# A change to a kernel

A Trainium2 kernel in Tile. Each change is traced through the code before it is run; then its result is given, and at the end why.

## The inputs

From the reference program:

~~~python
D_MODEL = 2048
BATCH = 1
SEQ = 512
DEPTH = 1
DEC_BATCH = 8
DEC_SEQ = 1
PAST_LEN = 4096
PAGE_SIZE = 128
MIX_WIDTH = D_MODEL
DN_WIDTH = MIX_WIDTH // 2
DN_HEADS = 8
DN_HEAD_DIM = DN_WIDTH // DN_HEADS
CONV_W = 4
CHUNK = 64
POOL_WIDTH = MIX_WIDTH - DN_WIDTH
POOL_WINDOWS = (2, 4, 8, 16)
N_POOL_GROUPS = len(POOL_WINDOWS)
POOL_GROUP = POOL_WIDTH // N_POOL_GROUPS
POOL_BUF = max(POOL_WINDOWS) - 1
D_FF = -(-8 * D_MODEL // (3 * 256)) * 256
IN_COLS = 4 * DN_WIDTH + 2 * DN_HEADS + POOL_WIDTH
EPS = 1e-6
kernel_name = "hymba_gdn_pool_decoder_step"
_drawn_inputs = setup_inputs
def setup_inputs(seed: int = 0) -> dict:
    key = jax.random.key(seed)
    ks = jax.random.split(key, 20)
    f32 = jnp.float32
    def nrm(k, shape, scale):
        return jax.random.normal(k, shape, f32) * scale
    x_prompt = nrm(ks[0], (BATCH, SEQ, D_MODEL), 1.0)
    x_sample = nrm(ks[1], (DEC_BATCH, DEC_SEQ, D_MODEL), 1.0)
    state_delta = nrm(ks[2], (DEPTH, DEC_BATCH, DN_HEADS, DN_HEAD_DIM, DN_HEAD_DIM), DN_HEAD_DIM ** -0.5)
    state_conv = nrm(ks[3], (DEPTH, DEC_BATCH, CONV_W - 1, 3 * DN_WIDTH), 1.0)
    state_pool = nrm(ks[4], (DEPTH, DEC_BATCH, POOL_BUF, POOL_WIDTH), 1.0)
    norm_mix = 1.0 + nrm(ks[5], (DEPTH, D_MODEL), 0.02)
    w_in = nrm(ks[6], (DEPTH, D_MODEL, IN_COLS), D_MODEL ** -0.5)
    conv_w = nrm(ks[7], (DEPTH, CONV_W, 3 * DN_WIDTH), CONV_W ** -0.5)
    a_log = jnp.log(jax.random.uniform(ks[8], (DEPTH, DN_HEADS), f32, 1.0, 16.0))
    dt = jnp.exp(jax.random.uniform(ks[9], (DEPTH, DN_HEADS), f32, math.log(1e-3), math.log(1e-1)))
    dt_bias = dt + jnp.log(-jnp.expm1(-dt))
    dn_norm = 1.0 + nrm(ks[10], (DEPTH, DN_HEAD_DIM), 0.02)
    w_pool = nrm(ks[11], (DEPTH, N_POOL_GROUPS, POOL_GROUP, POOL_GROUP), POOL_GROUP ** -0.5)
    pool_scale = 1.0 + nrm(ks[12], (DEPTH, POOL_WIDTH), 0.1)
    w_out = nrm(ks[13], (DEPTH, MIX_WIDTH, D_MODEL), (2 * DEPTH * MIX_WIDTH) ** -0.5)
    norm_ffn = 1.0 + nrm(ks[14], (DEPTH, D_MODEL), 0.02)
    w_gate_up = nrm(ks[15], (DEPTH, D_MODEL, 2 * D_FF), D_MODEL ** -0.5)
    w_down = nrm(ks[16], (DEPTH, D_FF, D_MODEL), (2 * DEPTH * D_FF) ** -0.5)
    norm_final = 1.0 + nrm(ks[17], (D_MODEL,), 0.02)
    return {"x_prompt": x_prompt, "x_sample": x_sample,
            "state_delta": state_delta, "state_conv": state_conv, "state_pool": state_pool,
            "norm_mix": norm_mix, "w_in": w_in, "conv_w": conv_w, "a_log": a_log,
            "dt_bias": dt_bias, "dn_norm": dn_norm, "w_pool": w_pool, "pool_scale": pool_scale,
            "w_out": w_out, "norm_ffn": norm_ffn, "w_gate_up": w_gate_up, "w_down": w_down,
            "norm_final": norm_final}
def setup_inputs(seed=0):
    import zlib
    import numpy as np
    out = dict(_drawn_inputs(seed))
    spreads = {}
    factors = {'dn_norm': 8.0, 'norm_ffn': 5.457, 'norm_final': 2.816}
    for name, (base, spread) in spreads.items():
        noise = np.random.default_rng([zlib.crc32(name.encode()), seed]).standard_normal(out[name].shape)
        drawn = base * np.exp(spread * noise) if base else spread * noise
        out[name] = __import__('jax').numpy.asarray(drawn.astype(out[name].dtype))
    for name, factor in factors.items():
        out[name] = (out[name] * factor).astype(out[name].dtype)
    return out
~~~

## The kernel

This version passes the check below. Parts that the changes do not touch are left out, as marked.

~~~python
from contextlib import ExitStack
import concourse.bass as bass
import concourse.tile as tile
from concourse import mybir
from concourse._compat import with_exitstack
from concourse.masks import make_identity
F32 = mybir.dt.float32
F32R = mybir.dt.float32r
I32 = mybir.dt.int32
AF = mybir.ActivationFunctionType
ALU = mybir.AluOpType
AX = mybir.AxisListType
PSUM = bass.MemoryType.PSUM
DRAM = bass.MemoryType.DRAM
P = 128
D = 2048
KT = D // P
NB = 8
SEQ = 512
NTOK = NB + SEQ
H = 8
NCH = 4
FF = 5632
FT = FF // P
EPS = 1e-6
POOLBUF = 15
# ... lines 27 to 35 stand in the diff
    "qts": 1, "fq": 2, "aq": 1, "vs": 1, "R": 2, "W": 2, "S": 2, "so": 2, "ro": 2, "s0": 2, "s2": 1, "kd": 4, "st": 2,
}
SKEW = 3
AHEAD = 2000
class Weave:
    def __init__(self):
        self.tracks, self.wait, self.now = ([], []), [0, 0], 0
    def add(self, task, track=0, delay=0):
        self.tracks[track].append((task, self.now + delay))
    def step(self):
        self.now += 1
        for i, tasks in enumerate(self.tracks):
            self.wait[i] -= 1
            while tasks and self.wait[i] <= 0 and self.now >= tasks[0][1]:
                n = next(tasks[0][0], None)
                if n is None:
                    tasks.pop(0)
                else:
                    self.wait[i] = n
    def finish(self, track):
        while self.tracks[track]:
            self.step()
@with_exitstack
def decoder_kernel(ctx, tc, x_prompt, x_sample, state_delta, state_conv, state_pool, norm_mix, w_in,
                   conv_w, a_log, dt_bias, dn_norm, w_pool, pool_scale, w_out, norm_ffn, w_gate_up,
                   w_down, norm_final, y_prompt, y_sample, nd_prompt, nc_prompt, np_prompt,
                   nd_sample, nc_sample, np_sample):
    nc = tc.nc
    te, act, dve, pool, sp = nc.tensor, nc.scalar, nc.vector, nc.gpsimd, nc.sync
    const = ctx.enter_context(tc.tile_pool(name="const", bufs=1))
    dram = ctx.enter_context(tc.tile_pool(name="dram", bufs=1, space=DRAM))
    ps_mm = ctx.enter_context(tc.tile_pool(name="ps_mm", bufs=3, space=PSUM))
    ps_dn = ctx.enter_context(tc.tile_pool(name="ps_dn", bufs=5, space=PSUM))
    wpl = ctx.enter_context(tc.tile_pool(name="wpl", bufs=3))
    xs_ = ExitStack()
    xpl = xs_.enter_context(tc.tile_pool(name="xpl", bufs=1))
    mpl = ctx.enter_context(tc.tile_pool(name="mpl", bufs=1, side="right"))
    c1s = ExitStack()
    c1 = c1s.enter_context(tc.tile_pool(name="c1", bufs=1, side="right"))
    def pst():
        return ps_dn.tile([P, 512], F32, tag="dn", name="dn")
# ... lines 77 to 81 left out
    pool.affine_select(out=triu, in_=ones, compare_op=ALU.is_ge, fill=0.0, base=0,
                       pattern=[[1, P]], channel_multiplier=-1)
    stril = c1.tile([P, P], F32, name="stril")
    pool.affine_select(out=stril, in_=ones, compare_op=ALU.is_gt, fill=0.0, base=0,
# ... lines 86 to 88 left out
    pool.affine_select(out=mneg, in_=mneg, compare_op=ALU.is_ge, fill=-30000.0, base=0,
                       pattern=[[1, P]], channel_multiplier=-1)
    striu = c1.tile([P, P], F32, name="striu")
    pool.affine_select(out=striu, in_=ones, compare_op=ALU.is_gt, fill=0.0, base=0,
# ... lines 93 to 95 left out
    for q in range(4):
        r = slice(32 * q, 32 * q + 32)
# ... lines 98 to 103 left out
    xh = xpl.tile([P, KT, NTOK], F32R, name="xh")
    xl = xpl.tile([P, KT, NTOK], F32R, name="xl")
    mixa = mpl.tile([P, 8, NTOK], F32, name="mixa")
    mixb = mpl.tile([P, 8, NTOK], F32, name="mixb")
    mix = [mixa[:, k, :] for k in range(8)] + [mixb[:, k, :] for k in range(8)]
    xhk = [xh[:, k, :] for k in range(KT)]
    xlk = [xl[:, k, :] for k in range(KT)]
    xs_d = dram.tile([KT, P, NTOK], F32, name="xs_d")
    h_d = dram.tile([KT, P, NTOK], F32, name="h_d")
    a_d = dram.tile([FP, P, 8, HALF], F32, name="a_d")
    weave = Weave()
    def granule(view, k0, n, mcols, parts=None):
        raw = wpl.tile([P, HG * P], F32, tag="raw", name="raw")
        hi = wpl.tile([P, HG * P], F32R, tag="hi", name="hi")
        lo = wpl.tile([P, HG * P], F32R, tag="lo", name="lo")
        f = n * mcols
        def load():
            sp.dma_start(raw[:, :f].rearrange("p (k c) -> p k c", k=n), view[:, k0:k0 + n, :])
        def cut(eng):
            if eng is act:
                act.copy(hi[:, :f], raw[:, :f])
            else:
                dve.tensor_tensor(lo[:, :f], raw[:, :f], hi[:, :f].bitcast(F32), op=ALU.subtract)
        if parts is None:
            with tc.high_priority(offset=AHEAD):
                load()
                cut(act)
                cut(dve)
        else:
            parts.append((load, cut))
        return (hi[:, :f].rearrange("p (k c) -> p k c", k=n),
                lo[:, :f].rearrange("p (k c) -> p k c", k=n))
    def weights(view, K, parts=None):
        ng = -(-K // HG)
# ... lines 138 to 140 left out
        for n in sizes:
            hi, lo = granule(view, k0, n, P, parts)
            for j in range(n):
                out.append((hi[:, j, :], lo[:, j, :]))
# ... lines 145 to 148 left out
    def step(acc, w, hi, lo, ci, k):
        c0, c1 = CHUNKS[ci]
        wh, wl = w[k]
        te.matmul(acc[ci], wh, hi[k][:, c0:c1], start=(k == 0), stop=False)
        te.matmul(acc[ci], wh, lo[k][:, c0:c1], start=False, stop=False)
        te.matmul(acc[ci], wl, hi[k][:, c0:c1], start=False, stop=(k == len(w) - 1))
    def product(w, hi, lo, evict, acc=None, done=0, skew=SKEW):
        K = len(w)
        acc = acc or accumulators()
        def finish(ci):
            with tc.high_priority(offset=AHEAD):
                evict(ci, *CHUNKS[ci], acc[ci])
        for i in range(K + skew):
            if i < K:
                if i >= done:
                    step(acc, w, hi, lo, 0, i)
                if i == K - 1:
                    finish(0)
            if i >= skew:
                step(acc, w, hi, lo, 1, i - skew)
                if i < K + skew - 1:
                    weave.step()
        finish(1)
        weave.step()
    def split(hi, lo, src):
        act.copy(hi, src)
        dve.tensor_tensor(lo, src, hi.bitcast(F32), op=ALU.subtract)
    def pow_mhalf(out, src):
        n = src.shape[0]
        pool.tensor_tensor(out, src, mhalf[:n, :src.shape[1]], op=ALU.pow)
# ... lines 179 to 202 left out
    with tc.tile_pool(name="ph0", bufs=2) as ph0, tc.high_priority(offset=10 * AHEAD), tc.manual_schedule():
# ... lines 204 to 212 left out
        def square_sums(ti, eng, cols=slice(0, D), j=0):
            src, out = xts[ti][:, cols], ss0[:, 2 * ti + j:2 * ti + j + 1]
            sq = ph0.tile([P, D], mybir.dt.bfloat16, name=f"sq{j}", bufs=1)[:, :src.shape[1]]
# ... lines 216 to 231 left out
        def rows(ti, pb):
            dve.tensor_copy(rb[:, span(ti)], pb[:, :P])
        class Block:
# ... lines 235 to 240 left out
            def turn(self):
                self.pt = pt = pst()
                for kk in range(4):
                    k = 4 * self.kg + kk
                    te.transpose(pt[:, kk * P:(kk + 1) * P], xts[self.ti][:, k * P:(k + 1) * P], ident)
# ... lines 246 to 270 left out
        for load, cut in parts[:3]:
# ... lines 272 to 287 left out
        def first(ci, k0, k1):
            for k in range(k0, k1):
                step(acc_first, w_first, xhk, xlk, ci, k)
        def second(ci, k0, k1):
            for k in range(k0, k1):
                step(acc_second, w_second, xhk, xlk, ci, k)
# ... lines 294 to 426 left out
    HB = H * NB
# ... lines 428 to 430 left out
    with ExitStack() as p1:
        p1.enter_context(tc.manual_schedule(engines={mybir.EngineType.PE}))
        gt = p1.enter_context(tc.tile_pool(name="gt", bufs=1))
        d1 = p1.enter_context(tc.tile_pool(name="d1", bufs=1))
        def d1tile(tag, shape, name, dtype=F32):
# ... lines 436 to 650 left out
        def keys(h):
            kT, nn = mixb[:, h % 4, 0:SEQ], mixb[:, 4 + h % 4, 0:SEQ]
            kd = kds[h] = d1tile("kd", [P, SEQ], "kd")
            _, dm = decay(h)
# ... lines 655 to 702 left out
        def delta(h, qT, vT):
# ... lines 704 to 751 left out
            S = None
            for c in range(NCH):
# ... lines 754 to 770 left out
                S2 = d1tile("S", [P, P], "S")
# ... lines 772 to 777 left out
                S = S2
# ... lines 779 to 798 left out
        def sample_norms():
# ... lines 800 to 809 left out
            sq = take(192).rearrange("p (a h b) -> p a h b", a=3, h=H)
# ... lines 811 to 835 left out
        def sample_out():
# ... lines 837 to 840 left out
            ks, qs, t1, us = take(HB), take(HB), take(HB), take(HB)
# ... lines 842 to 868 left out
        def conv_out():
            for half in range(2):
                pt = pst()
                te.transpose(pt[:96, 0:P], ccs[:, 4 * half:4 * half + 4, :].rearrange("p b t -> p (b t)"), ident)
                st = d1tile("st", [P, P], "st")
# ... lines 874 to 880 left out
            st = d1tile("st", [P, P], "st")
# ... lines 882 to 889 left out
        def pool_tile(t, operands):
# ... lines 891 to 895 left out
            def evict(ci, c0, c1, acc):
# ... lines 897 to 899 left out
                else:
                    act.copy(pe0[:, 15 + 256:15 + 512], acc)
# ... lines 902 to 905 left out
            while d < win:
                lo = 15 - (win - 2 * d)
                nxt = d1tile("g3", [P, 528], "pes")
                dve.tensor_tensor(nxt[:, lo:527], cur[:, lo:527], cur[:, lo - d:527 - d], op=ALU.add)
# ... lines 910 to 912 left out
            pw = d1tile("s2", [P, NTOK], "pw")
            dve.scalar_tensor_tensor(pw[:, NB:NTOK], cur[:, 15:527], 1.0 / win, pe0[:, 15:527],
                                     op0=ALU.mult, op1=ALU.subtract)
            dve.tensor_tensor(pw[:, 0:NB], spv[:, :, t], pcs[:, :, t], op=ALU.add)
            dve.scalar_tensor_tensor(pw[:, 0:NB], pw[:, 0:NB], 1.0 / win, pcs[:, :, t],
                                     op0=ALU.mult, op1=ALU.subtract)
            hi, lo = operands(t)
            split(hi, lo, pw)
        def pool_mix(gi, dh, dl):
            hi, lo = granule(wpv[:, gi], 0, 2, 256)
            yield 1
            for mo in range(2):
                w = [(hi[:, k, mo * P:(mo + 1) * P], lo[:, k, mo * P:(mo + 1) * P]) for k in range(2)]
                m = 8 + 2 * gi + mo
                for ci, (c0, c1) in enumerate(CHUNKS):
                    acc = {ci: pst()[:, :c1 - c0]}
                    for k in range(2):
                        step(acc, w, dh, dl, ci, k)
                    with tc.high_priority(offset=AHEAD):
                        act.activation(mix[m][:, c0:c1], acc[ci], AF.Copy, scale=pscale(m - 8))
                    yield 1
        def pool_out():
            pt = pst()
            te.transpose(pt[:64, 0:P], pcs.rearrange("p b t -> p (b t)"), ident)
            st = d1tile("st", [P, P], "st")
            dve.tensor_copy(st[:64, :], pt[:64, 0:P])
            for b in range(NB):
                act.dma_start(np_sample[0, b, 14, :].rearrange("(t p) -> t p", p=P), st[8 * b:8 * b + 8, :])
# ... lines 941 to 943 left out
            st = d1tile("st", [P, P], "st")
            dve.tensor_copy(st[:120, :], pt[:120, 0:P])
            sp.dma_start(np_prompt[0, 0].rearrange("j (t p) -> (j t) p", p=P), st[:120, :])
        def qv_tiles(h):
            utf = utfs[h % 2].rearrange("p a c j -> p (a c) j")
            for q in range(4):
                r = slice(32 * q, 32 * q + 32)
                sp.dma_start(utf[r, :, r], ud_d[h, q].rearrange("a c s j -> s (a c) j"))
# ... lines 952 to 957 left out
        for b in range(2):
            for h in range(4 * b, 4 * b + 4):
                qkv_tile(1, h, mixb[:, h % 4, 0:SEQ],
                         *{0: (w_first, acc_first, KT), 1: (w_second, acc_second, 8)}.get(h, ()))
# ... lines 962 to 976 left out
        def operands(t):
            gi = t // 2
            if gi not in splits:
                tags = ("ext", "ext") if gi == 3 else (("aq", "vs"), ("qts", "xt_"))[gi % 2]
                dh = [d1tile(x, [P, NTOK], "dh", F32R) for x in tags]
                dl = [d1tile("kd", [P, NTOK], "dl", F32R) for _ in range(2)]
# ... lines 983 to 989 left out
        order = [*range(8), 14, 15, 12, 13, 10, 11, 8, 9]
        for k in order[:14]:
            split(xhk[k], xlk[k], mix[k])
        w = weights(w_out[0].rearrange("(k p) c -> p k c", p=P)[:, :, 0:P], KT)
        w, his, los = ([x[k] for k in order] for x in (w, xhk, xlk))
        acc_out = accumulators()
        for i in range(KT + SKEW):
            if i == 14:
                weave.finish(1)
                for k in order[14:]:
                    split(xhk[k], xlk[k], mix[k])
            if i < KT:
                step(acc_out, w, his, los, 0, i)
            if i >= SKEW:
                step(acc_out, w, his, los, 1, i - SKEW)
            weave.step()
    c1s.close()
    def stacked(name, bufs=1, side="left"):
        stack = ExitStack()
        return stack, stack.enter_context(tc.tile_pool(name=name, bufs=bufs, side=side, reuse_waits="tile"))
    f12s, f12 = stacked("f12", side="right")
    def form_tiles(pool_, name):
        return tuple(pool_.tile([P, 8, HALF], F32R, name=name + x) for x in "hl")
    forms = {"B11": form_tiles(f12, "b11"), "B21": form_tiles(f12, "b21")}
    p2as, p2a = stacked("p2a", side="right")
    sqa = p2a.tile([P, NTOK], F32, name="sqa")
    rb2 = p2a.tile([P, NTOK], F32, name="rb2")
    sc0s, sc0 = stacked("sc0", side="right")
    wov = w_out[0].rearrange("(k p) c -> p k c", p=P)
    p2s, p2 = stacked("p2", 2, "right")
    def add_squares(m, c0, c1, pool_, sqa):
        if m == 0:
            act.activation(sqa[:, c0:c1], mix[m][:, c0:c1], AF.Square)
        else:
            sq = pool_.tile([P, 264], F32, tag="sq", name="sq", bufs=1)
            act.activation(sq[:, :c1 - c0], mix[m][:, c0:c1], AF.Square)
            dve.tensor_tensor(sqa[:, c0:c1], sqa[:, c0:c1], sq[:, :c1 - c0], op=ALU.add)
    def sample_state(h, hf):
        bs = slice(4 * hf, 4 * hf + 4)
# ... lines 1029 to 1040 left out
    def residual(m):
        xr = p2.tile([P, NTOK], F32, tag="xr", name="xr")
        sp.dma_start(xr, xs_d[m])
        def evict(ci, c0, c1, acc):
            dve.tensor_tensor(mix[m][:, c0:c1], acc, xr[:, c0:c1], op=ALU.add)
            add_squares(m, c0, c1, p2, sqa)
        return evict
    def scaled(m):
        act.activation(mix[m], mix[m], AF.Copy, scale=nffn(m))
    for m in range(KT - 2):
        evict = residual(m)
        if m:
            product(weights(wov[:, :, m * P:(m + 1) * P], KT), xhk, xlk, evict)
            scaled(m - 1)
        else:
            for ci, (c0, c1) in enumerate(CHUNKS):
                evict(ci, c0, c1, acc_out[ci])
        act.dma_start(h_d[m], mix[m])
        sample_state(*divmod(m, 2))
        if m in (6, 13):
            sample_state(*divmod(KT - 2 + m // 7, 2))
    wgv = w_gate_up[0].rearrange("(k p) c -> p k c", p=P)
    FORM = {"M1": ("A11", "B11"), "M2": ("A12", "B21"), "M3": ("S4", "B22"), "M4": ("A22", "T4"),
            "M5": ("S1", "T1"), "M6": ("S2", "T2"), "M7": ("S3", "T3")}
    FIRST = ("M1", "M2", "M4", "M7", "M6", "M5", "M3")
# ... lines 1066 to 1072 stand in the diff
        t = t[:, :src.shape[1] * P]
        sp.dma_start(t.rearrange("p (k c) -> p k c", c=P), src)
        return t
    def cut_raw(raw, pool_=wpl):
        n = raw.shape[1]
        hi = pool_.tile([P, HG * P], F32R, tag="hi", name="hi")[:, :n]
        lo = pool_.tile([P, HG * P], F32R, tag="lo", name="lo")[:, :n]
# ... lines 1080 to 1091 stand in the diff
        def load(self, name, t=None):
            self.raw[name] = load_raw(self.view(int(name[1]) - 1, int(name[2]) - 1), t)
        def cut(self, name, pool_=wpl):
            self.w[name] = cut_raw(self.raw[name], pool_)
        def add(self, name):
            r = self.raw
            a, b, dst, op = {"S3": ("A11", "A21", "A21", ALU.subtract), "S2": ("A22", "S3", "A22", ALU.subtract),
                             "S1": ("S2", "A11", "A11", ALU.add), "S4": ("A12", "S2", "A12", ALU.subtract)}[name]
            r[name] = r[dst]
            dve.tensor_tensor(r[name], r[a], r[b], op=op)
        def multiply(self, n):
            self.bank[n] = pst()[:, :HALF]
            passes(self.bank[n], self.w[FORM[n][0]], FORM[n][1])
        def combine(self, n):
            m1, u2, u3 = (cm[:, q, :] for q in range(3))
            b = self.bank
            if n == "M1":
                act.copy(m1, b[n])
            elif n == "M6":
# ... lines 1111 to 1113 left out
            elif n == "M5":
                self.out(1, 1, u3, b[n])
                dve.tensor_tensor(u2, u2, b[n], op=ALU.add)
            elif n == "M2":
                self.out(0, 0, m1, b[n])
            elif n == "M3":
                self.out(0, 1, u2, b[n])
        def plain(self, hook):
            w = self.w
            a, (b0, *c) = [pst()[:, :HALF] for _ in range(2)], [pst()[:, :HALF] for _ in range(3)]
            passes(a[0], w["A11"], "B11")
            passes(a[1], w["A21"], "B11")
            hook(0)
            for i in range(2):
                act.copy(cm[:, i, :], a[i])
            passes(b0, w["A12"], "B21")
            passes(c[0], w["A11"], "T1", stop=False)
            self.cut("A22")
            hook(1)
            self.out(0, 0, cm[:, 0, :], b0)
            passes(c[1], w["A21"], "T1", stop=False)
            hook(2)
            passes(c[0], w["A12"], "B22", start=False)
            b1 = pst()[:, :HALF]
            passes(b1, w["A22"], "B21")
            hook(3)
            self.out(0, 1, cm[:, 0, :], c[0])
            self.out(1, 0, cm[:, 1, :], b1)
            passes(c[1], w["A22"], "B22", start=False)
            hook(4)
            self.out(1, 1, cm[:, 1, :], c[1])
    def strassen(pairs, r21, hook, extra, order=FIRST):
        steps = [(q, n) for q in range(len(pairs)) for n in (order if q == len(pairs) - 1 else STEADY)]
        def block(i):
            return (pairs[steps[i][0]], FORM[steps[i][1]][0]) if i < len(steps) else (None, "")
        for i, (q, n) in enumerate(steps):
            j = i % 7
            hook(q, j)
            if q + 1 < len(pairs):
                swap = q + 2 == len(pairs) and order is FIRST
                name = {0: "A21", 2: "A11", 3: "A12" if swap else "A22", 4: "A22" if swap else "A12"}.get(j)
                if name:
                    pairs[q + 1].load(name, r21 if name == "A21" else None)
            (p, name), (p4, name4) = block(i + 3), block(i + 4)
            pool_ = extra if i % 4 == 0 else wpl
            if name4 in ("S1", "S2", "S3"):
                p4.add(name4)
            if name and name != "S4":
                p.cut(name, pool_)
            if name4 == "S4":
                p4.add(name4)
            pairs[q].multiply(n)
            pairs[q].combine(n)
            if name == "S4":
                p.cut(name, pool_)
    def gate_out(i, half, a, b):
        c = slice(HALF * half, HALF * half + HALF)
        dve.tensor_tensor(sg[:, i, c], a, b, op=ALU.add)
        act.activation(sg[:, i, c], sg[:, i, c], AF.Silu)
    def up_out(i, half, a, b):
        dve.tensor_tensor(quarters[:, 4 + 2 * i + half, :], a, b, op=ALU.add)
    def ffn_pair(fp, up):
        return Pair(lambda i, j: wgv[:, 8 * j:8 * j + 8, up * FF + (2 * fp + i) * P:up * FF + (2 * fp + i + 1) * P],
                    up_out if up else gate_out)
    gu = [ffn_pair(fp, up) for fp in range(FP) for up in range(2)]
# ... lines 1179 to 1191 stand in the diff
        for j, t0 in enumerate((0, P, HALF - P)):
            te.matmul(pn[:, 2 * j:2 * j + 2], sqa[:, HALF * half + t0:HALF * half + t0 + P], ones[:, 0:2],
                      start=True, stop=True)
        sv = p2a.tile([P, 3], F32, tag="sv", name="sv")
        rv = p2a.tile([P, 3], F32, tag="rv", name="rv")
        dve.tensor_scalar(sv, pn[:, 0:6].rearrange("p (j o) -> p j o", o=2)[:, :, 0], 1.0 / D, EPS,
                          op0=ALU.mult, op1=ALU.add)
        pow_mhalf(rv, sv)
        return rv
    def diagonals(rv):
        dg = p2a.tile([P, HALF], F32, tag="dg", name="dg", bufs=1)
        for j, (t0, n) in enumerate(((0, P), (P, P), (2 * P, HALF - 2 * P))):
            dve.tensor_scalar(dg[:, t0:t0 + n], ident[:, P - n:P], rv[:, j:j + 1], None, op0=ALU.mult)
        return dg
    def spread(half, dg):
        pb = pst()[:, :HALF]
        te.matmul(pb, ones, dg, start=True, stop=True)
        act.copy(rb2[:, HALF * half:HALF * half + HALF], pb)
    def part(hk, half, k0=0, k1=8):
        return (mixa, mixb)[hk][:, k0:k1, HALF * half:HALF * half + HALF]
    def normed(hk, half):
        rb = rb2[:, HALF * half:HALF * half + HALF]
        n = 3 if hk else 4
        for k0 in (0, n):
            x = part(hk, half, k0, k0 + n)
            dve.tensor_tensor(x, x, rb.rearrange("p (o c) -> p o c", o=1).broadcast_to([P, n, HALF]), op=ALU.mult)
# ... lines 1218 to 1220 left out
    def subtract(dst, a, b):
        for r in (slice(0, 4), slice(4, 8)):
            dve.tensor_tensor(dst[:, r, :], a[:, r, :], b[:, r, :], op=ALU.subtract)
    def cut_form(name, src):
        hi, lo = forms[name]
        cuts = [slice(k, k + 2) for k in range(0, 8, 2)]
        for r in cuts:
            act.copy(hi[:, r, :], src[:, r, :])
        for r in cuts:
            dve.tensor_tensor(lo[:, r, :], src[:, r, :], hi[:, r, :].bitcast(F32), op=ALU.subtract)
    last_m = (KT - 2, KT - 1)
    raw = {(m, q): load_raw(wov[:, 8 * q:8 * q + 8, m * P:(m + 1) * P]) for m in last_m for q in range(2) if (m, q) != (KT - 1, 1)}
    wo = {(m, 0): cut_raw(raw[m, 0]) for m in last_m[:1]}
    raw[KT - 1, 1] = load_raw(wov[:, 8:16, (KT - 1) * P:KT * P])
    wo[KT - 2, 1] = cut_raw(raw[KT - 2, 1])
    gu[0].load("A11")
    wo[KT - 1, 0] = cut_raw(raw[KT - 1, 0])
    gu[0].load("A21")
    wo[KT - 1, 1] = cut_raw(raw[KT - 1, 1], sc0)
    gu[0].load("A12")
    evs = {m: residual(m) for m in last_m}
    scaled(KT - 3)
    acc = {}
    def columns(m, ci, k0, k1):
        c0, c1 = CHUNKS[ci]
        if k0 == 0:
            acc[m, ci] = ps_mm.tile([P, c1 - c0], F32, tag="mm", name="mm")
        for k in range(k0, k1):
            wh, wl = (x[:, k % 8, :] for x in wo[m, k // 8])
            te.matmul(acc[m, ci], wh, xhk[k][:, c0:c1], start=k == 0, stop=False)
            te.matmul(acc[m, ci], wh, xlk[k][:, c0:c1], start=False, stop=False)
            te.matmul(acc[m, ci], wl, xhk[k][:, c0:c1], start=False, stop=k == KT - 1)
    def finish(m, ci):
        c0, c1 = CHUNKS[ci]
        evs[m](ci, c0, c1, acc[m, ci])
        act.dma_start(h_d[m][:, c0:c1], mix[m][:, c0:c1])
# ... lines 1257 to 1260 left out
    columns(KT - 2, 1, 0, 5)
    rv = roots(0)
    columns(KT - 2, 1, 5, 11)
    spread(0, diagonals(rv))
    columns(KT - 2, 1, 11, KT)
    normed(0, 0)
    gu[0].cut("A11")
    gu[0].load("A22")
    cut_form("B11", part(0, 0))
    finish(KT - 2, 1)
    columns(KT - 1, 1, 0, KT)
    gu[0].cut("A21")
    gu[1].load("A11")
    finish(KT - 1, 1)
    normed(1, 0)
    xs_.close()
    p2s.close()
# ... lines 1278 to 1284 stand in the diff
        forms[x] = form_tiles(fl, x)
    fls["T4"], fl = stacked("flT4")
    t4h = fl.tile([P, 8, HALF], F32R, name="T4h")
    g1, g2, g3 = ([pst()[:, :HALF] for _ in range(2)] for _ in range(3))
    passes(g1[0], gu[0].w["A11"], "B11")
    passes(g1[1], gu[0].w["A21"], "B11", ks=range(4))
    rv = roots(1)
    gu[0].cut("A12")
    gu[1].load("A21")
    passes(g1[1], gu[0].w["A21"], "B11", ks=range(4, 8))
    dg = diagonals(rv)
    cut_form("B21", part(1, 0))
    spread(1, dg)
    gu[0].cut("A22", sc0)
    gu[1].load("A12")
    passes(g2[0], gu[0].w["A12"], "B21")
    passes(g2[1], gu[0].w["A22"], "B21")
    for j in range(2):
        act.copy(cm[:, j, :], g1[j])
    normed(0, 1)
    subtract(part(0, 0), part(0, 1), part(0, 0))
    cut_form("T1", part(0, 0))
    for j in range(2):
        gate_out(j, 0, cm[:, j, :], g2[j])
    passes(g3[0], gu[0].w["A11"], "T1", stop=False)
    passes(g3[1], gu[0].w["A21"], "T1", stop=False)
    normed(1, 1)
    cut_form("B22", part(1, 1))
    passes(g3[0], gu[0].w["A12"], "B22", start=False)
    passes(g3[1], gu[0].w["A22"], "B22", start=False)
    gu[1].cut("A11")
    gu[1].load("A22")
    subtract(part(0, 1), part(1, 1), part(0, 1))
    gu[1].cut("A21")
    gu[2].load("A11")
    cut_form("T3", part(0, 1))
    for j in range(2):
        gate_out(j, 1, cm[:, j, :], g3[j])
    gu[1].cut("A12")
    subtract(part(1, 1), part(1, 1), part(0, 0))
    cut_form("T2", part(1, 1))
    sc0s.close()
    p2as.close()
    flls, fll = stacked("fll", side="right")
    forms["T4"] = (t4h, fll.tile([P, 8, HALF], F32R, name="T4l"))
    subtract(part(1, 0), part(1, 0), part(1, 1))
    def second(step):
        if step == 0:
            gu[2].load("A22")
            cut_form("T4", part(1, 0))
            gu[2].load("A21", fb[:, 0:1024])
        elif step == 1:
            gu[2].load("A12")
        elif step == 2:
            gu[2].cut("A11")
            gu[2].add("S3")
        elif step == 3:
            gu[2].cut("A22")
        else:
# ... lines 1344 to 1470 stand in the diff
            elif x[0] in "A-":
                p.cut(x.strip("-"))
            elif x[0] == "S":
# ... lines 1474 to 1494 stand in the diff
        clock[0] += 1
# ... lines 1496 to 1518 stand in the diff
        for j, t in enumerate(tiles):
            te.matmul(pn[:NT, 2 * j:2 * j + 2], sq2[:, NT * t:NT * t + NT], ones[:, 0:2], start=True, stop=True)
        sv = wdp.tile([P, 3], F32, tag="sv", name="sv", bufs=2)
        rv = wdp.tile([P, 3], F32, tag="rv", name="rv", bufs=2)
        dve.tensor_scalar(sv[:NT, :n], pn[:NT, 0:2 * n].rearrange("p (j o) -> p j o", o=2)[:, :, 0], 1.0 / D, EPS,
                          op0=ALU.mult, op1=ALU.add)
# ... lines 1525 to 1531 stand in the diff
                te.transpose(pt[:, kk * P:(kk + 1) * P], mix[4 * kg + kk][:, NT * t:NT * t + NT], ident)
            o = ot[:, 512 * kg:512 * (kg + 1)]
            if kg % 2 == 0:
                act.activation(o, pt, AF.Copy, scale=r)
            else:
                dve.tensor_scalar(o, pt, r, None, op0=ALU.mult)
                c = slice(512 * (kg - 1), 512 * (kg + 1))
                if t == 0:
                    sp.dma_start(y_sample.rearrange("b s d -> (b s) d")[:, c], ot[:NB, c])
                r0 = max(NT * t, NB)
                sp.dma_start(y_prompt[0][r0 - NB:NT * t + NT - NB, c], ot[r0 - NT * t:, c])
    rv = token_roots((0, 1))
    tokens(0, rv[0])
    tokens(1, rv[1])
# ... lines 1546 to 1552 stand in the diff
_OUTS = [((1, 512, 2048), 'float32'), ((8, 1, 2048), 'float32'), ((1, 1, 8, 128, 128), 'float32'),
         ((1, 1, 3, 3072), 'float32'), ((1, 1, 15, 1024), 'float32'), ((1, 8, 8, 128, 128), 'float32'),
         ((1, 8, 3, 3072), 'float32'), ((1, 8, 15, 1024), 'float32')]
def kernel(**inputs):
    import numpy as _np
    import concourse.bacc as _bacc
    import concourse.tile as _tile
    from concourse import mybir as _mybir
    from concourse.bass_utils import run_bass_kernel_spmd as _run
    nc = _bacc.Bacc("TRN2", target_bir_lowering=False, num_devices=1)
    arrays, args = {}, []
    for name in _INS:
        a = _np.ascontiguousarray(inputs[name])
        arrays[f"in_{name}_dram"] = a
        args.append(nc.dram_tensor(f"in_{name}_dram", a.shape, _mybir.dt.from_np(a.dtype), kind="ExternalInput").ap())
    for i, (shape, dtype) in enumerate(_OUTS):
        dt = _mybir.dt.from_np(_np.dtype(dtype))
        args.append(nc.dram_tensor(f"out_{i}_dram", shape, dt, kind="ExternalOutput").ap())
# ... lines 1571 to 1573 left out
    return tuple(r.results[0][f"out_{i}_dram"] for i in range(len(_OUTS)))
~~~

## The check

Each version is built for the chip and then run in the instruction-level simulator with its race detector on. The run must end, and the outputs must be finite and agree with the reference within bounds. A version can fail by a data race, a semaphore race, a deadlock, NaN or inf, wrong values, a read of memory that it has not written, or a refusal by the build. The simulator fills memory that was never written with NaN and refuses most reads of bytes that still belong to an earlier tile. Tile gives a tile its slot at its first write; tiles of one tag take their slots in the order in which the code first writes them, while other ready work may be reordered; a deadlock over slots is found when the kernel is built. The race detector takes semaphore waits and drains, with what follows from them, as order. Queue order serves between TensorE's matmuls and transposes, except in the row-tile case below; on another engine it does not order a compute instruction's write after an earlier compute instruction's read, whatever the distance. It also counts as data races, when nothing orders them, two engines on one PSUM bank and 32-partition quadrant, reads included; two matmuls from different row tiles of one tiling mode into one bank and quadrant; and two Pool instructions in which different Q7 cores both read or both write the same 16 partitions, the cores being counted from each operand's start partition. A wait on an engine's compute instruction covers its earlier compute instructions. Most reads of SBUF or PSUM bytes last written under another tensor's name are refused, padding included.

## Change 1, to the kernel above

~~~diff
--- before.py
+++ after.py
@@ -27,9 +27,7 @@
 CHUNKS = ((0, 264), (264, 520))
 HALF = NTOK // 2
 FP = FT // 2
-PF = 6
-DP = 2
-READY = (0, 0, 0, 1, 2, 3, 3)
+SIZES = (7, 7, 8)
 HG = 8
 BUFS = {
     "ext": 2, "y": 1, "ys": 2, "g3": 3, "junk": 1, "ss": 2, "rr": 2, "nb": 1, "u": 1, "tm": 2, "xt_": 1, "uu": 2,
@@ -1066,7 +1064,7 @@
     STEADY = ("M1", "M4", "M7", "M6", "M5", "M2", "M3")
     fb = mixb.rearrange("p k c -> p (k c)")
     quarters = mixa[:, 0:4, :].rearrange("p k c -> p (k c)").rearrange("p (q c) -> p q c", q=8)
-    rows = [mixa[:, 4:6, :], mixa[:, 6:8, :], mixb[:, 2:4, :], mixb[:, 4:6, :], mixb[:, 6:8, :]]
+    rows = [mix[m] for m in (4, 5, 10, 11, 12, 13, 14, 15)]
     def load_raw(src, t=None):
         if t is None:
             t = wpl.tile([P, HG * P], F32, tag="raw", name="raw")
@@ -1080,12 +1078,12 @@
         act.copy(hi, raw)
         dve.tensor_tensor(lo, raw, hi.bitcast(F32), op=ALU.subtract)
         return [x.rearrange("p (k c) -> p k c", c=P) for x in (hi, lo)]
-    def passes(acc, w, form, start=True, stop=True, ks=range(8)):
+    def passes(acc, w, form, start=True, stop=True, ks=None):
         (wh, wl), (xf, xg) = w, forms[form]
-        for k in ks:
+        for k in ks or range(wh.shape[1]):
             te.matmul(acc, wh[:, k, :], xf[:, k, :], start=start and k == 0, stop=False)
             te.matmul(acc, wh[:, k, :], xg[:, k, :], start=False, stop=False)
-            te.matmul(acc, wl[:, k, :], xf[:, k, :], start=False, stop=stop and k == 7)
+            te.matmul(acc, wl[:, k, :], xf[:, k, :], start=False, stop=stop and k == wh.shape[1] - 1)
     class Pair:
         def __init__(self, view, out):
             self.view, self.out, self.raw, self.w, self.bank = view, out, {}, {}, {}
@@ -1179,13 +1177,11 @@
     def gated(fp):
         dve.tensor_tensor(quarters[:, 0:4, :], quarters[:, 4:8, :],
                           sg.rearrange("p i (h c) -> p (i h) c", h=2), op=ALU.mult)
-        if fp >= PF:
-            q = quarters
-            pool.tensor_tensor(q[:, 4:8:2, :], q[:, 1:4:2, :], q[:, 0:2, :], op=ALU.subtract)
-            pool.tensor_tensor(q[:, 5, :], q[:, 3, :], q[:, 4, :], op=ALU.subtract)
-            pool.tensor_tensor(q[:, 7, :], q[:, 2, :], q[:, 5, :], op=ALU.subtract)
-        n = 8 if fp >= PF else 4
-        pool.dma_start(a_d[fp][:, 0:n, :], quarters[:, 0:n, :])
+        q = quarters
+        pool.tensor_tensor(q[:, 4:8:2, :], q[:, 1:4:2, :], q[:, 0:2, :], op=ALU.subtract)
+        pool.tensor_tensor(q[:, 5, :], q[:, 3, :], q[:, 4, :], op=ALU.subtract)
+        pool.tensor_tensor(q[:, 7, :], q[:, 2, :], q[:, 5, :], op=ALU.subtract)
+        pool.dma_start(a_d[fp], q)
     ctx.enter_context(tc.manual_schedule())
     def roots(half):
         pn = pst()
@@ -1278,7 +1274,6 @@
     cms, cmp_ = stacked("cmp")
     cm = cmp_.tile([P, 3, HALF], F32, name="cm")
     sg = cmp_.tile([P, 2, NTOK], F32, name="sg")
-    xcs, xcp = stacked("xc")
     fls = {}
     for x in ("B22", "T1", "T2", "T3"):
         fls[x], fl = stacked("fl" + x)
@@ -1344,127 +1339,61 @@
             gu[2].cut("S3")
             gu[2].add("S2")
     gu[1].plain(second)
-    slots, late = [], []
-    def load_slot(i):
-        sp.dma_start(rows[i % 5], a_d[i][:, 0:4, :].rearrange("p (k h) c -> p k (h c)", k=2))
-    def fill_slot(i):
-        t, st = slots[i], rows[i % 5]
-        act.copy(t[:, :, 0, :], st)
-        dve.tensor_tensor(t[:, :, 1, :], st, t[:, :, 0, :].bitcast(F32), op=ALU.subtract)
-        if i + 5 < PF:
-            load_slot(i + 5)
-    def during(q, j):
-        pair = q + 2
-        if j == 1 and pair % 2 == 0:
-            gated(pair // 2 - 1)
-        if pair == len(gu) - 1:
-            if j == 0:
-                for i in range(5):
-                    load_slot(i)
-            elif j == 3:
-                flls.close()
-                fls["T4"].close()
-                f12s.close()
-                ar = ctx.enter_context(tc.tile_pool(name="ar", bufs=1, side="right", reuse_waits="tile"))
-                late.append(ar)
-                slots.extend(ar.tile([P, 2, 2, NTOK], F32R, name=f"s{i}") for i in range(PF))
-            for i in range(READY[max(j - 1, 0)], READY[j]):
-                fill_slot(i)
-            for i in ((), (), (), (0,), (1, 2), (), ())[j]:
-                chunk_load(i)
-            if j == 5:
-                chunk_cut(0)
-    wdv = w_down[0].rearrange("(k p) c -> p k c", p=P)
-    chunk = {}
-    def chunk_load(g):
-        m, h = divmod(g, 2)
-        chunk[g] = load_raw(wdv[:, PF * h:PF * h + PF, m * P:(m + 1) * P])
-    def chunk_cut(g):
-        chunk[g] = cut_raw(chunk[g])
-    strassen(gu[2:], fb[:, 0:1024], during, xcp)
-    gated(FP - 1)
-    for x in ("T3", "T2", "T1", "B22"):
-        fls[x].close()
-    xcs.close()
-    cms.close()
-    wdp = ctx.enter_context(tc.tile_pool(name="wd", bufs=1, reuse_waits="tile"))
-    cm = wdp.tile([P, 3, HALF], F32, name="cm2")
-    r21 = wdp.tile([P, HG * P], F32, name="r21")
+    wds, wdp = stacked("wd", side="right")
     sq2 = wdp.tile([P, NTOK], F32, name="sq2")
-    stage = [stacked("st")]
-    fm = ctx.enter_context(tc.tile_pool(name="fm", bufs=1, side="right", reuse_waits="tile"))
-    for x in ("B11", "B21", "T1", "B22"):
-        forms[x] = form_tiles(fm, "d" + x)
     QUARTER = ("B11", "B12", "B21", "B22", "T1", "T2", "T3", "T4")
+    wdq = w_down[0].rearrange("(q j p) c -> p q j c", j=2, p=P)
+    stage, spare = [], []
     def fill(name, part_):
         hi, lo = forms[name]
-        for r in range(0, 8, 2):
-            st = stage[-1][1].tile([P, NTOK], F32, tag="st", name="st", bufs=4).rearrange("p (k c) -> p k c", k=2)
-            fp = PF + 8 * part_ + r
-            pool.dma_start(st, a_d[fp:fp + 2, :, QUARTER.index(name), :].rearrange("k p c -> p k c"))
-            act.copy(hi[:, r:r + 2, :], st)
-            dve.tensor_tensor(lo[:, r:r + 2, :], st, hi[:, r:r + 2, :].bitcast(F32), op=ALU.subtract)
-    for i in range(3, PF):
-        fill_slot(i)
-    for m in range(3):
-        sp.dma_start(mix[m], h_d[m])
-    acc = None
-    for g in range(2 * KT):
-        m, h = divmod(g, 2)
-        if g + 1 < 2 * KT:
-            chunk_cut(g + 1)
-        if g + 3 < 2 * KT:
-            chunk_load(g + 3)
-        if h == 0:
-            acc = [pst()[:, :HALF] for _ in range(2)]
-            if m + 3 < KT:
-                sp.dma_start(mix[m + 3], h_d[m + 3])
-        for ci in range(2):
-            c = slice(HALF * ci, HALF * ci + HALF)
-            for k in range(PF):
-                (wh, wl), x = (t[:, k, :] for t in chunk[g]), slots[(PF * h + k) // 2][:, k % 2]
-                te.matmul(acc[ci], wh, x[:, 0, c], start=h == k == 0, stop=False)
-                te.matmul(acc[ci], wh, x[:, 1, c], start=False, stop=False)
-                te.matmul(acc[ci], wl, x[:, 0, c], start=False, stop=h == 1 and k == PF - 1)
-            if h:
-                dve.tensor_tensor(mix[m][:, c], mix[m][:, c], acc[ci], op=ALU.add)
-        if g in (4, 11, 18, 25):
-            fill(("B11", "B21", "T1", "B22")[g // 7], 0)
-    wdq = w_down[0].rearrange("(q j p) c -> p q j c", j=2, p=P)
+        n = SIZES[part_]
+        for r in range(0, n, 2):
+            k = min(2, n - r)
+            if part_ == 0:
+                st = rows[len(spare) % len(rows)]
+                spare.append(name)
+            else:
+                st = stage[-1][1].tile([P, NTOK], F32, tag="st", name="st", bufs=4)
+            st = st.rearrange("p (k c) -> p k c", k=2)[:, 0:k, :]
+            fp = sum(SIZES[:part_]) + r
+            pool.dma_start(st, a_d[fp:fp + k, :, QUARTER.index(name), :].rearrange("k p c -> p k c"))
+            act.copy(hi[:, r:r + k, :], st)
+            dve.tensor_tensor(lo[:, r:r + k, :], st, hi[:, r:r + k, :].bitcast(F32), op=ALU.subtract)
     ready, adding, clock = [], [], [0]
     def squares(now=False):
         if ready and (now or ready[0][3] < clock[0]):
             m, c0, c1, _ = ready.pop(0)
             x = mix[m][:, c0:c1]
-            sq = sq2 if m == 0 else wdp.tile([P, NTOK], F32, tag="sq", name="sq")
+            first = m == 2 * ORDER[0]
+            sq = sq2 if first else wdp.tile([P, NTOK], F32, tag="sq", name="sq")
             act.activation(sq[:, c0:c1], x, AF.Square)
             act.activation(x, x, AF.Copy, scale=nfin(m))
-            if m:
+            if not first:
                 adding.append((sq[:, c0:c1], sq2[:, c0:c1]))
     def add_up(eng=pool):
         while adding:
             sq, total = adding.pop(0)
             eng.tensor_tensor(total, total, sq, op=ALU.add)
     def down_pair(part_, mp):
-        q0 = PF + 8 * part_
+        q0, q1 = sum(SIZES[:part_]), sum(SIZES[:part_ + 1])
         def out(i, half, a, b):
             m, c0 = 2 * mp + i, HALF * half
             x = mix[m][:, c0:c0 + HALF]
             dve.tensor_tensor(x, x, a, op=ALU.add)
             dve.tensor_tensor(x, x, b, op=ALU.add)
-            if part_ == DP - 1:
-                if mp == 7:
+            if part_ == len(SIZES) - 1:
+                if mp == ORDER[-1]:
                     ready.append((m, c0, c0 + HALF, clock[0]))
                 elif half:
                     ready.append((m, 0, NTOK, clock[0]))
-        return Pair(lambda i, j: wdq[:, q0:q0 + 8, j, (2 * mp + i) * P:(2 * mp + i + 1) * P], out)
-    dps = [[down_pair(part_, mp) for mp in range(8)] for part_ in range(DP)]
+        return Pair(lambda i, j: wdq[:, q0:q1, j, (2 * mp + i) * P:(2 * mp + i + 1) * P], out)
+    ORDER = (3, 2, 5, 6, 7, 4, 0, 1)
+    dps = [[down_pair(part_, mp) for mp in ORDER] for part_ in range(len(SIZES))]
+    r21s = fb[:, 0:HG * P], sg.rearrange("p i c -> p (i c)")[:, 0:HG * P]
     TAIL = {0: ("+A21",), 2: ("+A11",), 3: ("+A12",), 4: ("+A22",), 5: ("A11",), 6: ("A21",)}
     LAST = {0: ("+A11", "+A21", "+A12", "T3"), 1: ("+A22", "B11"), 2: ("A11",), 3: ("T1", "A21"), 4: ("B21", "A12")}
-    NEXT = {0: ("+A11", "+A22", "+A21"), 1: ("+A12",), 2: ("A11", "S3"), 3: ("A22",), 4: ("-S3", "S2")}
-    HEAD = {1: ("T4",), 2: ("T3",), 3: ("T2",)}
-    SECOND = {0: ("B22",), 2: ("T2",)}
-    def turn(events, p, part_=0):
+    HEAD = {0: ("B22", "+A11", "+A22", "+A21"), 1: ("+A12",), 2: ("A11", "S3"), 3: ("A22",), 4: ("-S3", "S2", "T2")}
+    def turn(events, p, r21, part_=0):
         for x in events:
             if x[0] == "+":
                 p.load(x[1:], r21 if x == "+A21" else None)
@@ -1474,21 +1403,29 @@
                 p.add(x)
             else:
                 fill(x, part_)
-    for k, x in enumerate(("T3", "T2", "T4")):
-        forms[x] = tuple(late[0].tile([P, 8, HALF], F32R, name=f"d{x}{y}", tag=f"s{2 * k + z}")
-                         for z, y in enumerate("hl"))
-    turn(("+A11", "+A21", "+A12", "+A22", "A11", "A21", "A12"), dps[0][0])
-    def first(step):
-        turn(NEXT.get(step, ()), dps[0][1])
-        turn(HEAD.get(step, ()), None, 0)
-    def tail(q, j):
-        if q == 5:
-            turn(TAIL.get(j, ()), dps[0][7])
-    def last(step):
-        turn(LAST[step], dps[1][0], 1)
-    def second(step):
-        turn(SECOND.get(step, ()), None, 1)
-        turn(NEXT.get(step, ()), dps[1][1])
+    def run(pairs, r21, hook=None, order=FIRST, last=None):
+        if stage:
+            stage.pop()[0].close()
+        def during(q, j):
+            if hook:
+                hook(q, j)
+            if last and q == len(pairs) - 1:
+                turn(TAIL.get(j, ()), last, r21)
+        xcs, xcp = stacked("xc")
+        strassen(pairs, r21, during, xcp, order)
+        xcs.close()
+        stage.append(stacked("st"))
+    def cross(part_, last, done=None):
+        r21, r21_ = r21s if part_ == 0 else r21s[1:] * 2
+        last.cut("A12")
+        fill("T4", part_)
+        last.plain(lambda step: turn(LAST[step], dps[part_][0], r21, part_))
+        if done:
+            done()
+        dps[part_][0].plain(lambda step: turn(HEAD[step], dps[part_][1], r21_, part_))
+    def hidden(q, j):
+        if j == 1 and q % 2 == 0:
+            gated(q // 2)
     def sums(q, j):
         add_up(pool if q < 6 else dve)
         squares(q == 6 and j > 4)
@@ -1496,23 +1433,25 @@
         if q == 6 and j == 5:
             squares(True)
             add_up(dve)
-    def run(part_, n, hook, order=FIRST):
-        stage.pop()[0].close()
-        xcs, xcp = stacked("xc2")
-        strassen(dps[part_][1:n], r21, hook, xcp, order)
-        xcs.close()
-        stage.append(stacked("st2"))
-    dps[0][0].plain(first)
-    run(0, 7, tail, STEADY)
-    dps[0][7].cut("A12")
-    fill("T4", 1)
-    dps[0][7].plain(last)
-    dps[1][0].plain(second)
-    run(1, 8, sums)
+    run(gu[2:-1], r21s[0], hidden, STEADY, gu[-1])
+    for m in (6, 7):
+        pool.dma_start(mix[m], h_d[m])
+    cross(0, gu[-1], lambda: gated(FP - 1))
+    for mp in ORDER[1:]:
+        for m in (2 * mp, 2 * mp + 1):
+            pool.dma_start(mix[m], h_d[m])
+    for part_ in range(1, len(SIZES)):
+        run(dps[part_ - 1][1:-1], r21s[1], None, STEADY, dps[part_ - 1][-1])
+        cross(part_, dps[part_ - 1][-1])
+    run(dps[-1][1:], r21s[1], sums)
     for _ in range(2):
         squares(True)
         add_up(dve)
+    stage.pop()[0].close()
+    for x in ("T4", "T3", "T2"):
+        fls[x].close()
     NT = NTOK // 5
+    fins, fin = stacked("fin")
     def token_roots(tiles):
         pn = pst()
         n = len(tiles)
@@ -1525,7 +1464,7 @@
         pow_mhalf(rv[:NT, :n], sv[:NT, :n])
         return {t: rv[:NT, j:j + 1] for j, t in enumerate(tiles)}
     def tokens(t, r):
-        ot = late[0].tile([P, D], F32, name=f"ot{t}", tag=f"s{(4, 5, 0, 1, 2)[t]}")[:NT]
+        ot = fin.tile([P, D], F32, name=f"ot{t}")[:NT]
         for kg in range(4):
             pt = pst()[:NT]
             for kk in range(4):
@@ -1546,7 +1485,12 @@
     rv = token_roots((2, 3, 4))
     for t in (2, 3, 4):
         tokens(t, rv[t])
-    stage.pop()[0].close()
+    fins.close()
+    for x in ("T1", "B22"):
+        fls[x].close()
+    cms.close()
+    for x in (wds, flls, f12s):
+        x.close()
 _INS = ['x_prompt', 'x_sample', 'state_delta', 'state_conv', 'state_pool', 'norm_mix', 'w_in', 'conv_w',
         'a_log', 'dt_bias', 'dn_norm', 'w_pool', 'pool_scale', 'w_out', 'norm_ffn', 'w_gate_up', 'w_down',
         'norm_final']
~~~

### Trace

1. The hunks in order.
 - Constants: `SIZES = (7, 7, 8)` replaces `PF`, `DP` and `READY`.
 - `rows` becomes eight `[P, 520]` views: mix 4, 5 and 10 to 15.
 - `passes` takes its k count from `wh.shape[1]`.
 - `gated` always makes T1 to T4 and stores all eight quarters.
 - `xcs` is no longer opened below the form pools.
 - The plain down product, with its slots, `ar`, `fm`, `cm2` and `r21` tiles, is gone. `wd` opens on the right, and `fill` stages through `rows` (part 0) or `st`.
 - `squares`, `down_pair`, `ORDER`, `r21s`, `HEAD`, `run`, `cross` and `hidden` schedule three parts. The `ot` tiles go to a new pool `fin`, and the closes move to the end.

2. Constants and `passes`. 7+7+8 = 22 = FP. For a 7-row part, `view` gives `wdq[:, q0:q1, j, ...]` with shape [128, 7, 128]. `load_raw` slices to 896 columns, and `cut_raw` returns [128, 7, 128]. The loop runs k = 0..6 and stops at k == 6. The gate/up weights have 8 rows, so stop is at 7. `ks=range(4)` is truthy and `range(4, 8)` too. Row 7 of a form holds old data in parts 0 and 1, but k never reaches 7; part 2 writes rows 0..7 with r = 0, 2, 4, 6. In a 7-row fill r = 6 gives k = 1, so `[:, 0:1, :]` of the stage is written, copied and subtracted. Closed.

3. `gated`. Slots 0..3 are B11, B12, B21, B22. `q[:, 4:8:2] = q[:, 1:4:2] - q[:, 0:2]` gives 4 = B12-B11 = T1 and 6 = B22-B12 = T3. Slot 5 = B22-T1 = T2, slot 7 = B21-T2 = T4. This is the form that `subtract(part(1, 0), part(1, 0), part(1, 1))` gives, and the order of `QUARTER`. The Pool instructions all start at partition 0, so each Q7 core reads only its own partitions. The DMA out of all 8 slots is followed by `up_out` writes to slots 4..7, tracked as accesses to `mixa`.

4. Is each `gated(fp)` placed after both its halves? `gu[2:-1]` is gu[2]..gu[42], 41 pairs. `hidden` at q = 0, j = 1 calls gated(0), whose pair gu[1] is done; q = 20 calls gated(10) during gu[22]; q = 40 calls gated(20) during gu[42]. In the printed lines, gu[42] writes `sg` only at its out steps, from M5 (j = 4), after j = 1. gu[43] runs in `cross(0, ...)` and `done` calls gated(21). All 22 are stored. Part 0 fills read a_d[0..6], stored long before. Part 1 and 2 fills come after `done`.

5. Does the staging or a weight buffer overwrite live mix rows? `quarters` is mix 0..3 and `fb[:, 0:1024]` lies in mix 8, 9. `rows` avoids both. Part 0 makes 7 fills of 4 stages, 28 stages over 8 rows; stage 8 reuses mix 4 after its copy and subtract, tracked on the same tile. Mix 6, 7 are loaded before `cross(0)` and are touched by nobody else. `dps[0][0]` is mp = ORDER[0] = 3, so its `out` adds into mix 6, 7: loaded. The rest (4, 5, 10..15, 8, 9, 0..3) are loaded after cross(0), before `run(dps[0][1:-1], ...)`. Mix 8, 9 held `dps[0][0]`'s A21, cut at LAST 3; mix 0..3 were read by gated(21)'s DMA, earlier in the code. Closed by the position of the load loop.

6. `r21s[1]` is `sg`, 1040 columns flattened, 1024 used. First load is HEAD 0 of cross(0) ("+A21" with `r21_`), after `done()` whose multiply reads `sg`. Later parts use `r21s[1:] * 2`, which is (sg, sg). In cross(1), `last`'s A21 was cut at TAIL 6, then LAST 0 loads A21, LAST 3 cuts it, and HEAD 0 loads the next. S3 is written into it at HEAD 2 and cut by "-S3" at HEAD 4. The strassen load of the next A21 at j = 0 follows. Reads stay under the name sg.

7. Forms. During `last.plain`, T4 and T3 have no further use; B11 is refilled at LAST 1, after both B11 passes; T1 at LAST 3, after `c[1]`'s T1 pass; B21 at LAST 4, after `b1`. B22 waits for HEAD 0, after `last`'s final B22 pass, and is first needed after hook(2). T2 comes at HEAD 4, before M6. All seven are refilled in every part.

8. Slot deadlock over raw/hi/lo (3 each)? At LAST 0 only old A22 is raw-live, and +A11, +A12 make 3. Its cut precedes hook(1), freeing +A22. For hi/lo: old A11, A21, A12 live; the A22 cut follows A11's last pass; LAST 2, 3, 4 cut after the last passes of old A21, A12, A22. In strassen every i % 4 == 0 goes to `xc`, whose former block i-1 is already multiplied; other i see two wpl blocks plus one. At TAIL 5: blocks n-2, n-1 and A11; at TAIL 6: n-1, A11, A21. Three each time. gu enters with A11, A22 and S3 cut, which matches STEADY's first three blocks, and i = 0 uses `xc`.

9. Squares. In part 2, m = 6 is the first appended with full width, so `first` picks `sq2`, which is written in columns 0..519 before any add. The last pair is ORDER[-1] = 1 (mix 2, 3), at q = 6 of `dps[-1][1:]`, seven pairs, so `sums` still matches. `ORDER` is bound before `squares` runs.

10. Space. New down-phase peak without const, bytes per partition: left wpl 36864, cm 3136 (padded), sg 4160, four forms 66560, T4h 8320, st 8320 = 127360; right mpl 33280, f12 33280, fll 8320, wd 2080+2080+128 = 79168. Total 206528. The old down phase: 36864+3136+4096+4160+128+8320 = 56704, plus mpl 33280, fm 66560, slots 49920 = 206464. The growth is 64 bytes. The limit is about 208 KiB, in this phase leaving about 6,300 for const, whose tiles are left out. The old gate phase, with xc 8192 below the forms and p2a and sc0 (about 5.3 KiB and 8 KiB) on the right, came to roughly 207000, already above the new peak. The question is closed as far as the printed lines permit.

11. `fin` holds 5 x 8192 = 40960; the closed T4h, T3, T2 free 8320+16640+16640 = 41600. It fits. Left closes: st, T4, T3, T2, fin, T1, B22, cmp; right: wd, fll, f12. Both are last-in first-out. Pools use `reuse_waits="tile"`, and every ot row that is read is written by `tokens` first.

12. PSUM: each `plain` takes 2+3 banks; `b1` reuses a bank of `a`, copied to `cm` after hook(0). Tile orders accesses within one slot. `cm` stays open until the last pair.

13. Weighing. No step found a fault. The riskiest new access is part 0's staging in mix rows that later receive h_d; it closes at `for mp in ORDER[1:]` after cross(0), with mix 6, 7 kept out of `rows`. Reuse of `sg` closes at `if done: done()` before the HEAD loads. The remaining doubt is the unseen const size and rounding from more Strassen terms. The forecast is a pass.

Verdict before the run: it passes the check (chance of passing: 88 in 100).

### Result

The version passed the check.

## Why change 1 passed

A near version read memory that it had not written, or went out of bounds:

~~~text
RuntimeError: Attempt to read data for sbuf tensor sq2_10379 (id: 1040) accessed memory that's potentially conflicting with
  - hi_9913 (line 1076, id: 1018)
~~~

From that version to this one:

~~~diff
--- before.py
+++ after.py
@@ -1365,8 +1365,9 @@
             m, c0, c1, _ = ready.pop(0)
             x = mix[m][:, c0:c1]
-            sq = sq2 if m == 0 else wdp.tile([P, NTOK], F32, tag="sq", name="sq")
+            first = m == 2 * ORDER[0]
+            sq = sq2 if first else wdp.tile([P, NTOK], F32, tag="sq", name="sq")
             act.activation(sq[:, c0:c1], x, AF.Square)
             act.activation(x, x, AF.Copy, scale=nfin(m))
-            if m:
+            if not first:
                 adding.append((sq[:, c0:c1], sq2[:, c0:c1]))
     def add_up(eng=pool):
~~~

The easiest place to break is the seed of the running sum of squares. `ORDER = (3, 2, 5, 6, 7, 4, 0, 1)` finishes mix 6 first in the last part, through `out`'s `ready.append((m, 0, NTOK, clock[0]))`, and mix 0 only in the seventh pair. `first = m == 2 * ORDER[0]` is true for m = 6, so its squares go straight into all 520 columns of `sq2`, and `if not first:` queues no add for them. Mix 7 and every later row then add onto written data.

The near version kept `m == 0` and `if m:`. Mix 6 went to an `sq` tile and `add_up` ran `total, total, sq` on `sq2`, which nothing had written. The message says so: a read of `sq2_10379` meets bytes of `hi_9913`, a tile from `cut_raw`. These are likely left from a right-side pool such as the closed `sc0`, since `wd` now opens on that side; the message does not name the pool. Had that read been let through, mix 0 would later have overwritten the partial sum (not run).

The deciding rule comes from the code plus the message: an accumulator's first access must be a write under its own name.

On a chip. No chip run of this version is shown, and a pass in the simulator leaves that open.

The trace in hindsight. The forecast was right. Step 9 decided it: m = 6 comes first at full width, so `sq2` is written before any add, exactly what the near version lacked. Step 13 ranked the mix-row staging as riskiest instead; the near run shows a break at `sq2`, while step 5's argument for the rows holds. Recounts agree: 22 stored pairs, 28 part-0 stages, 206528 against 206464 bytes, 40960 against 41600 for `fin`. In step 4, "only at its out steps, from M5 (j = 4)" rests on left-out lines, because the `out` call for (1, 0) is not printed; `gated` still precedes it, as the hook at j = 1 runs before M4. The pass settles the open const size, and the rounding doubt in the simulator only.

To carry over. When a change reorders the trips that feed a running sum, check that the test choosing the seeding write names the trip that now comes first, and that the same trip skips the add.
